# A change to a kernel

A Trainium2 kernel in raw Bass. Each change is traced through the code before it is run; then its result is given, and at the end why.

## The inputs

From the reference program:

~~~python
D_MODEL = 1024
BATCH = 1
SEQ = 256
DEPTH = 1
HEAD_DIM = 64
DSA_HEADS = 16
DSA_KV_DIM = 64
IDX_HEADS = 8
IDX_DIM = 32
DSA_TOPK = 256
NSA_HEADS = 16
NSA_KV_HEADS = 2
NSA_GROUP = NSA_HEADS // NSA_KV_HEADS
CMP_BLOCK = 32
CMP_STRIDE = 16
SEL_BLOCK = 64
SEL_TOPN = 4
WINDOW = 512
SSD_INNER = 2 * D_MODEL
SSD_HEAD_DIM = 64
SSD_HEADS = SSD_INNER // SSD_HEAD_DIM
SSD_GROUPS = 4
SSD_HPG = SSD_HEADS // SSD_GROUPS
SSD_STATE = 128
SSD_CONV_DIM = SSD_INNER + 2 * SSD_GROUPS * SSD_STATE
CONV_WIDTH = 4
SSD_CHUNK = 128
D_FF = 4 * D_MODEL
Q_BLOCK = 128
EPS = 1e-6
NEG = -1e30
IN_SPLITS = (DSA_HEADS * HEAD_DIM, DSA_KV_DIM, DSA_KV_DIM, IDX_HEADS * IDX_DIM, IDX_DIM, IDX_HEADS,
             NSA_HEADS * HEAD_DIM, 6 * NSA_KV_HEADS * HEAD_DIM, 3 * NSA_HEADS,
             SSD_INNER, SSD_CONV_DIM, SSD_HEADS, 3 * D_MODEL)
D_IN = sum(IN_SPLITS)
DEPTH_2 = 2
EPS_RMS = 1e-6
EPS_LN = 1e-5
W_CONV = D_MODEL
CONV_K = 31
W_POOL = D_MODEL
POOL_WINDOWS = (2, 4, 8, 16)
def setup_inputs(seed=0):
    out = dict(first_inputs(seed))
    for name, value in second_inputs(seed + 1).items():
        if name != "x":
            out[name + "_2"] = value
    return out
def setup_inputs(seed=0):
    import zlib
    import numpy as np
    out = dict(_drawn_inputs(seed))
    spreads = {}
    factors = {'dsa_q_norm': 8.0,
     'dsa_k_norm': 8.0,
     'nsa_q_norm': 8.0,
     'nsa_k_norm': 8.0,
     'nsa_cmp_pos': 8.0,
     'ssd_conv_b': 3.809,
     'ssd_d': 6.833,
     'ssd_norm_g': 5.202,
     'norm2_g': 3.207,
     'norm_even_2': 7.798,
     'conv_a_b_2': 61.642,
     'ln_a_g_2': 64.0,
     'ln_a_b_2': 64.0,
     'pool_b_2': 31.372,
     'pool_scale_2': 2.826,
     'norm_odd_2': 39.04,
     'conv_c_b_2': 36.08,
     'b_rg_2': 195.674,
     'b_ig_2': 64.0,
     'final_norm_2': 23.088}
    for name, (base, spread) in spreads.items():
        noise = np.random.default_rng([zlib.crc32(name.encode()), seed]).standard_normal(out[name].shape)
        drawn = base * np.exp(spread * noise) if base else spread * noise
        out[name] = jnp.asarray(drawn.astype(out[name].dtype))
    for name, factor in factors.items():
        out[name] = (out[name] * factor).astype(out[name].dtype)
    return out
~~~

## The kernel

This version passes the check below. Parts that the changes do not touch are left out, as marked.

~~~python
from contextlib import ExitStack
import concourse.bass as bass
from concourse import mybir
F32 = mybir.dt.float32
F32R = mybir.dt.float32r
ALU = mybir.AluOpType
ACT = mybir.ActivationFunctionType
AX = mybir.AxisListType
P = 128
S = 256
NT = S // P
D = 1024
KD = D // P
HD = 64
NEG = -1e30
MARK = -3e38
TOPK = 64
SCALE = HD ** -0.5
N_CMP = 15
SSD_H = 32
FFC = 4 * D // P
LRU_H = 12
CONV_K = 31
WINDOWS = (2, 4, 8, 16)
RING = 5
HIS = 3
AHEAD = 2
TOK = 408
TOK_IW, TOK_NG, TOK_DT, TOK_DV, TOK_VS, TOK_VW = 0, 8, 56, 88, 152, 280
COLUMNS = [("norm1", 8), ("dq_g", 1), ("dk_g", 1), ("nq_g", 1), ("nk_g", 3), ("cmp_pos", 64),
# ... lines 31 to 34 left out
AT, _n = {}, 0
for _name, _w in COLUMNS:
    AT[_name] = _n
    _n += _w
NCOLS = _n
PHASES = [("iq", 2, 8), ("ik", 1, 8), ("dk", 1, 8), ("kc", 1, 8), ("vc", 1, 8), ("ks", 1, 8), ("kw", 1, 8),
# ... lines 41 to 44 left out
ON_VECTOR = {"br_dsa", "br_nsa", "br_ssd", "ff1", "xr"}
TOKENS = {"w_out": 4, "ff2": 16, "even_yb": 4, "even_ya": 4, "odd_out": 6}
TOKEN_TAG = {"w_out": "mix", "ff2": "ff", "even_yb": "yb", "even_ya": "ya", "odd_out": "ly"}
CLOSES = {1: "w_out", 2: "ff2", 3: "even_ya", 4: "odd_out"}
ON_POOL = {"ly": 9, "ya": 6}
TWICE = {"xbc", "sz", "a_gate", "b_gate", "gate", "pool"}
LATE_TAG = {"iq": "h0u", "ik": "h0u", "dk": "h0u", "kc": "h0u", "vc": "h0u", "ks": "h0u", "kw": "h0u", "val_glu": "h2u"}
HEAD = [("job", "iq", 0), ("job", "iq", 1), ("job", "ik", 0), ("job", "dk", 0), ("job", "kc", 0), ("job", "vc", 0),
        ("job", "ks", 0), ("job", "kw", 0)]
LATE = HEAD + [("job", "val_glu", j) for j in range(6)]
GAIN = {"h0u": "norm1", "y": "ssd_g", "h1": "norm2", "h2u": "even_g", "h3u": "odd_g"}
TURNED = {"h1": 1, "h2u": 2, "h3u": 3}
HF_ROUND = {0: 0, 2: 1, 3: 2}
PLAIN = {"b_val", "pool"}
XT, HH, HL, DQ, NQ, SZ, XB, MGA, MGB, XD = 0, 8, 16, 24, 32, 40, 56, 80, 88, 96
KCP, DK, KC, VC, KS, KW = 40, 44, 45, 46, 47, 48
WTOK, HF0 = 56, 69
WCMP = 80
RL, IDX = 96, 100
IQ, IKZ = 112, 114
XW, HST = 112, 116
HF = 116
FFH, FFL, FFR, FFS = 24, 56, 88, 92
UB, VA, TA, AC, GA, GB, BV, DP, YA, YB, YAL, YBL, SQ = 24, 33, 41, 49, 57, 65, 73, 82, 90, 98, 106, 33, 114
XC, U2, WG, H3L, GG, LA, W1, H3H, LYH, LYL = 24, 36, 48, 84, 60, 72, 96, 108, 36, 72
ARENA = 124
def opening(steps):
    out, at = [], 0
# ... lines 73 to 83 left out
def schedule():
    out = []
    jobs = {name: [("job", name, i) for i in range(n)] for name, n, _ in PHASES}
    def token_parts(name):
        n = TOKENS[name]
        return [(u, t) for u in range(n) for t in range(NT)]
    def residual(q, tag=None):
        name, n = CLOSES[q], TOKENS[CLOSES[q]]
        for half in range(2):
            for u, t in token_parts(name):
                out.append(("tm", name, half, u, t))
                if half == 1 and u == 0 and tag:
                    out.append(("xt", q, 0, t))
                    if t == 1:
                        for c in range(4):
                            out.extend([("split", tag, c), ("lo", tag, c)])
                        if q > 1:
                            out.extend([("xcopy", q, 0), ("xcopy", q, 1)])
                if half == 1 and (u, t) == (n - 1, 1) and tag:
                    out.append(("xt", q, 1, 0))
                if u == n - 1:
                    out.extend([("res", name, half, t)])
                    if not tag:
                        out.append(("xg", half, t))
                    if tag is None or (half, t) != (1, 1):
                        out.append(("sq", q, half, t))
                    if not tag and half == 0:
                        out.append(("pre", t))
                    if not tag and half == 1:
                        out.append(("fin", t))
        if not tag:
            return
        out.append(("xt", q, 1, 1))
        for c in range(4, 8):
            out.extend([("split", tag, c), ("lo", tag, c)])
        out.append(("sq", q, 1, 1))
        if q > 1:
            out.extend([("xcopy", q, 2), ("xcopy", q, 3), ("stat", q)])
        else:
            out.append(("stat", q))
# ... lines 124 to 188 left out
    at = 0
# ... lines 190 to 221 left out
    even_yb = []
    for half in range(2):
# ... lines 224 to 232 left out
    conv = 0
    order = first + a_gate + jobs["b_gate"] + pool
    for n, job in enumerate(order):
# ... lines 236 to 250 left out
        if n >= 5 and (n < 24 or n < 38 and n % 4 < 3):
            out.append(("econv", conv))
            conv += 1
            if conv in (7, 15, 23):
                out += [("ebias", conv // 8 * 2 + 2), ("ebias", conv // 8 * 2 + 3)]
            if conv in (11, 19, 27):
                out += [("lnm", conv // 8 * 2 - 2), ("lnm", conv // 8 * 2 - 1)]
        if job[1] == "b_val" and job[2] < 7:
            out.append(("winsum", job[2]))
        elif job == jobs["b_gate"][2]:
            out.append(("winsum", 7))
        elif job[1] == "pool":
            if job[2] >= 2:
                out.append(("split", "yb", job[2] - 2))
    out += [("econv", 30), ("econv", 31), ("split", "yb", 6), ("split", "yb", 7)]
    assert conv == 30
    out += sum(even_yb[0:3], []) + [("lnm", 6), ("lnm", 7)] + [("lns", c) for c in range(8)] + [("lsq", c) for c in range(8)]
    out += even_yb[3] + [("lnv",)]
    for c in range(8):
        out += (even_yb[4 + c // 3] if c % 3 == 0 else []) + [("lnout", c)]
        if c >= 2:
            out.append(("split", "ya", c - 2))
    out += [("split", "ya", 6), ("split", "ya", 7)] + even_yb[7]
    residual(3, "h3u")
    for j in range(12):
        out.append(jobs["xr"][j])
        if j == 1:
            out += [("bcast", 3), ("spread", 3)]
        if j > 0:
# ... lines 280 to 320 left out
def psum_tenants(steps):
    turns = {"proj": [], "score": [], "turn": [], "pv": [], "mean": []}
    where = {}
    def add(group, key, readers):
        where[key] = (group, len(turns[group]))
        turns[group].append(readers)
    for s in steps:
# ... lines 328 to 337 left out
        elif k in ("tok", "cmp_mm", "idx", "st"):
            add("score", s, "A")
        elif k in ("sA", "pA", "cbt"):
# ... lines 341 to 348 left out
        elif k in ("vcmp", "pT", "sB", "btr"):
# ... lines 350 to 354 left out
        elif k == "uB":
            add("pv", s, "D")
        elif k in ("norm", "acum", "ynorm"):
            add("mean", s, "A")
        elif k == "qsq":
            add("pv", s, "A")
        elif k == "lns" and s[1] == 0:
            add("mean", ("ln",), "D")
        elif k == "lnv":
            add("mean", s, "A")
    return where, turns
def program(nc, x_t, x_tok, w_stream, w_tok, w_cmp, w_rgi, cols, rows, g_rows, out):
    steps = schedule()
    where, turns = psum_tenants(steps)
    slots = {"proj": 3, "score": 2, "turn": 1, "pv": 1, "mean": 1}
    blocks, first, unit_at = {}, {}, {}
    at, milestone, used, filled_at = 0, 0, {}, {}
# ... lines 372 to 393 left out
    with ExitStack() as ctx:
        def sb(name, shape):
            return ctx.enter_context(nc.sbuf_tensor(name, shape, F32))
        def psum(name, shape):
            return ctx.enter_context(nc.psum_tensor(name, shape, F32))
        sems = {}
        def sem(name):
            if name not in sems:
                sems[name] = ctx.enter_context(nc.semaphore(name))
            return sems[name]
        def under(name, shape, back):
            return nc.alloc_sbuf_tensor_at(name, shape, F32R, offset=nc.sbuf_base - back)
# ... lines 406 to 409 left out
        ring_hi = ctx.enter_context(nc.sbuf_tensor("ring_hi", [P, HIS, 8, P], F32R))
        par = sb("par", [P, NCOLS])
# ... lines 412 to 417 left out
        root = sb("root", [P, 2, S])
# ... lines 419 to 434 left out
        ident = sb("ident", [P, P])
        ones = sb("ones", [P, P])
        mean_d = sb("mean_d", [P, P])
# ... lines 438 to 442 left out
        small = sb("small", [P, 64])
        gates = sb("gates", [P, NT, 48])
        sp = sb("sp", [P, 6, 76])
        dta = sb("dta", [P, 64])
        ea = sb("ea", [P, 32])
        ac = sb("ac", [P, 96])
        dec = sb("dec", [P, 32])
        half = sb("half", [P, 180])
        m8 = sb("m8", [P, 8])
        srow = sb("srow", [P, 4, 8])
        crow = row[:, 0:48].rearrange("p (r h) -> p r h", r=3)
        g_row = kk_s[:, :, :, :].rearrange("p t a s -> p (t a s)")
        diag = root[:, 0, :].rearrange("p (t n) -> p t n", t=NT)
        wtmp = kk_w[:, :, :, :].rearrange("p a b s -> p a (b s)")[:, :, 0:272]
        bank = {"proj": [psum(f"p_proj{i}", [P, 512]) for i in range(3)],
                "score": [psum(f"p_score{i}", [P, 512]) for i in range(2)],
                "turn": [psum("p_turn", [P, 512])]}
# ... lines 460 to 462 left out
        rin = bank["mean"][0][:, S:2 * S]
        filled = {g: sem(f"{g}_filled") for g in turns}
        gate_reads = [sum("D" in r for r in turns["proj"][:where[s][1] + 1]) for s in steps
                      if s[0] == "job" and s[1] in ("sz", "a_gate", "b_gate", "gate")]
        read = {(g, e): sem(f"{g}_read_{'act' if e == 'A' else 'dve'}") for g in turns for e in "AD"}
        w_in = [sem(f"w_in{i}") for i in range(RING)]
        def A(c, n=1):
            return arena[:, c, :] if n == 1 else arena[:, c:c + n, :]
        def R(c):
            return arena_r[c // 4][:, c % 4, :]
        def flat(c, n):
            return arena[:, c:c + n, :].rearrange("p c s -> p (c s)")
# ... lines 475 to 483 left out
        def col(name, i=0):
            return par[:, AT[name] + i:AT[name] + i + 1]
        def gate_of(j):
            if j < 16:
                return A((MGA if j < 8 else MGB) + j % 8)
            return [kk_w[:, 0, 0, :], kk_w[:, 0, 1, :], kk_w[:, 1, 0, :], kk_w[:, 1, 1, :],
                    caus[:, 0, :], caus[:, 1, :], sqb[:, 1, :], root[:, 1, :]][j - 16]
        def ln_gate(c):
            return (bank["score"] + bank["turn"] + bank["pv"])[c % 4][:, 0:S]
        def lru_sum(h):
            at = (bank["turn"] + bank["pv"] + bank["score"])[h // 2 % 4]
            return at[:, S * (h % 2):S * (h % 2) + S]
        def slot(key):
            g, n = where[key]
            return bank[g][n % slots[g]][:, 0:256 if g == "mean" else 512]
        def turn(key):
            return where[key][1]
        def x_at(half, t):
            return sbuf_s[:, 2 * t + half, :]
        def turned(q, c):
            return slot(("xT", q, 2 * (c // 4) + c % 2))[:, S * (c // 2 % 2):S * (c // 2 % 2) + S]
        def stat(q, what, n=1, at=0):
            k = 8 * q + {"sum": 0, "mean": 4, "inv": 6}[what] + at
            return small[:, k:k + n]
        def out_at(half, t):
            return flat(HF + 4 * t + 2 * half, 2)
        def readers_done(eng, key):
            g, n = where[key]
            prev = n - slots[g]
            if prev >= 0:
                for e in turns[g][prev]:
                    eng.wait_ge(read[g, e], sum(e in r for r in turns[g][:prev + 1]))
        def was_read(eng, key, reader="A"):
            g, n = where[key]
            eng.wait_ge(read[g, reader], sum(reader in r for r in turns[g][:n + 1]))
        parts = {"h0u": (lambda c: A(XT + c), lambda c: R(DQ + c), lambda c: R(NQ + c), None, "G"),
                 "y": (lambda c: A(XB + c), lambda c: R(SZ + c), lambda c: R(XB + c), None, "G"),
# ... lines 521 to 533 left out
        def source_count(tag, c):
            return c + 1 + (8 * HF_ROUND[int(tag[1])] if tag[0] == "h" else 0)
# ... lines 536 to 540 left out
        def on_gpsimd(u):
            if unit_of[u] in ("br_dsa", "dq", "nq", "val_glu", "b_gate", "a_gate", "even_yb", "xr"):
                return True
            if unit_of[u] == "iq":
                return hi_turn[u] == 1
            if unit_of[u] in ("xbc", "gate"):
                return hi_turn[u] % 3 > 0
            return hi_turn[u] % 2 == 0
# ... lines 549 to 552 left out
        def remainder(eng, u):
            eng.wait_ge(sem("w_hi_ready"), hi_turn[u])
            return eng.tensor_tensor(ring_lo[:, u % RING, :, :].rearrange("p k n -> p (k n)"),
                                     ring[:, u % RING, :, :].rearrange("p k n -> p (k n)"),
                                     ring_hi[:, hi_slot[u], :, :].rearrange("p k n -> p (k n)").bitcast(F32),
                                     ALU.subtract)
        def part_remainder(eng, tag, c):
            src, hi, lo, _, _ = parts[tag]
            eng.wait_ge(sem(f"hi_{tag}"), c + 1)
            return eng.tensor_tensor(lo(c), src(c), hi(c).bitcast(F32), ALU.subtract)
        qn = [(A(DK), S, 52), (A(KS), S, 54), (A(KW), S, 55),
              (kcr[:, 0, :, :].rearrange("p g n -> p (g n)"), 64, 53)]
        def soft(i):
            if i < 16:
                return i // 8, i % 8, kk_d[:, :, :], DQ, dmask, TOK_DV, None
            u, kind = (i - 16) // 2, (i - 16) % 2
            t, c = u // 8, u % 8
            g = c // 4
            kk = (kk_w if kind else kk_s)[:, g, :, :]
            return t, c, kk, NQ, caus, (TOK_VW if kind else TOK_VS) + 64 * g, kind + 1
        CONSTS, ZEROS, IKZ_ZEROS = 5 + 4 * 16, 21, 17
        SMALL_ZEROS = 14
        block = ctx.enter_context(nc.Block())
        @block.sync
        def _(sp_eng):
            sp_eng.dma_start(par[:, :], cols).then_inc(sem("par_in"), 16)
            for u in range(n_units):
                if u == 1:
# ... lines 581 to 592 left out
                if u == unit_at["even_ya", 1, 1]:
                    sp_eng.wait_ge(sem("yaf_ready"), 8)
                    sp_eng.dma_start(flat(WG, 12), w_rgi).then_inc(sem("wrgi_in"), 16)
                sp_eng.dma_start(ring[:, u % RING, :, :].rearrange("p k n -> p (k n)"),
# ... lines 597 to 606 left out
            def note(semaphore):
                n = str(semaphore.name)
                counts[n] = counts.get(n, 0) + 1
                last[:] = [semaphore, counts[n]]
            def settle():
                if last:
                    pool.wait_ge(*last)
                    last.clear()
            def link(ins):
                ins.then_inc(sem("pool_chain"), 1)
                note(sem("pool_chain"))
                settle()
            n = [0]
            def const(ins):
                ins.then_inc(consts, 1)
                note(consts)
                n[0] += 1
# ... lines 624 to 717 left out
        def _(act):
            act.dma_start(row[:, :], rows).then_inc(sem("row_in"), 16)
            counts, last = {}, []
            def note(semaphore):
                n = str(semaphore.name)
                counts[n] = counts.get(n, 0) + 1
                last[:] = [semaphore, counts[n]]
            def settle():
                if last:
                    act.wait_ge(*last)
                    last.clear()
            def link(ins):
                ins.then_inc(sem("act_chain"), 1)
                note(sem("act_chain"))
                settle()
            def take(key):
                act.wait_ge(filled[where[key][0]], turn(key) + 1)
                return slot(key)
# ... lines 736 to 738 left out
            for s in steps:
# ... lines 740 to 774 left out
                                   bias=stat(4, "mean", 1, t), scale=1.0 / D).then_inc(sem("rms_ready"), 1); note(sem("rms_ready"))
# ... lines 776 to 817 left out
                elif k == "vcmp":
                    ps = take(s)
                    for b in range(2):
                        for g in range(2):
                            for h in range(2):
                                r = 32 * (2 * b + h)
                                ins = act.activation(vcl[r:r + N_CMP, 2 * b + g, 64 * h:64 * h + 64],
                                                     ps[32 * g:32 * g + N_CMP, 0:64], ACT.Copy)
                    ins.then_inc(read["turn", "A"], 1); note(read["turn", "A"])
                elif k == "qroot":
                    ps = take(s)
# ... lines 829 to 835 left out
                elif k == "pT":
                    act.activation(pct[:, s[1], :], take(s), ACT.Copy).then_inc(read["turn", "A"], 1)
                elif k == "sE":
                    i = s[1]
# ... lines 840 to 847 left out
                elif k == "sB":
# ... lines 849 to 853 left out
                    act.activation(sbuf_t[:, i % 2, 0:256 * (t + 1)], ps[:, 0:256 * (t + 1)], ACT.Copy)\
                        .then_inc(read["turn", "A"], 1); note(read["turn", "A"])
                elif k == "sC" and s in where:
                    i = s[1]
                    t, c, _, q, _, _, _ = soft(i)
                    act.wait_ge(sem("pv_done"), i + 1)
                    act.activation(A(q + c)[:, P * t:P * t + P], slot(s)[:, 0:P], ACT.Copy)\
                        .then_inc(read["pv", "A"], 1); note(read["pv", "A"])
                elif k == "xsilu":
                    j = s[1]
                    was_read(act, ("job", "xbc", j), "D")
                    if j >= 1:
                        act.wait_ge(sem("silu_done"), j)
                    act.activation(xth, A(XB + j), ACT.Tanh).then_inc(sem("xtanh"), 1); note(sem("xtanh"))
                elif k == "btr":
                    ps = take(s)
                    act.activation(bmt[:, :, :].rearrange("p g n -> p (g n)"), ps, ACT.Copy)\
                        .then_inc(read["turn", "A"], 1); note(read["turn", "A"])
                elif k == "st":
                    g = s[1]
# ... lines 874 to 926 left out
                    else:
                        ins = act.activation(hi(c), src(c), ACT.Copy)
                    ins.then_inc(sem(f"hi_{tag}"), 1); note(sem(f"hi_{tag}"))
                elif k == "ynorm":
                    ps = take(s)
                    act.activation(root[:, 0, :], ps, ACT.Sqrt, bias=small[:, 3:4], scale=0.5).then_inc(read["mean", "A"], 1); note(read["mean", "A"])
                elif k == "lsq":
                    c = s[1]
                    act.wait_ge(sem("lsub"), c + 1)
                    act.activation(A(SQ + c), A(AC + c), ACT.Square).then_inc(sem("lsq_ready"), 1); note(sem("lsq_ready"))
                elif k == "lnv":
                    ps = take(s)
                    act.activation(root[:, 0, :], ps, ACT.Sqrt, bias=small[:, 1:2]).then_inc(read["mean", "A"], 1); note(read["mean", "A"])
                elif k == "lnout":
                    c = s[1]
                    act.wait_ge(sem("ln_z"), c + 1)
                    if c >= 4:
                        act.wait_ge(sem("yaf_ready"), c - 3)
                    act.activation(ln_gate(c), A(AC + c), ACT.Tanh, bias=half[:, 8 + c:9 + c], scale=2.0)\
                        .then_inc(sem("ln_tanh"), 1); note(sem("ln_tanh"))
                elif k == "uroot":
                    h = s[1]
                    act.wait_ge(sem("u_ready"), h + 1)
                    act.activation(A(U2 + h), A(U2 + h), ACT.Sqrt).then_inc(sem("usqrt"), 1); note(sem("usqrt"))
                elif k == "ysq":
                    c = s[1]
# ... lines 953 to 955 left out
                    if c >= 3:
                        act.wait_ge(sem("ysum_done"), c - 2)
                    act.activation(th[:, c % 3, :], A(XB + c), ACT.Square).then_inc(sem("ysq_ready"), 1); note(sem("ysq_ready"))
                elif k == "ffsq":
                    j = s[1]
                    was_read(act, ("job", "ff1", j), "D")
                    if j >= 4:
                        act.wait_ge(sem("lo_ff"), j - 3)
                    act.activation(A(FFS + j % 4), A(FFR + j % 4), ACT.Square).then_inc(sem("ffs_ready"), 1); note(sem("ffs_ready"))
                elif k == "nsq":
                    _, q, c = s
                    act.wait_ge(sem(f"x_in{c - c % 2}"), 16)
                    act.activation(A(HF0 + c), A(XT + c), ACT.Square).then_inc(sem("sq_ready"), 1); note(sem("sq_ready"))
                elif k == "ebias":
                    c = s[1]
# ... lines 971 to 977 left out
                elif k == "wcopy":
# ... lines 979 to 982 left out
                    if m < 2:
                        act.wait_ge(sem("yaf_ready"), 8)
                    if m >= 4:
                        act.wait_ge(sem("lyf_ready"), 2 * m - 6)
# ... lines 987 to 1001 left out
                elif k == "job" and s[1] not in ON_VECTOR:
# ... lines 1003 to 1022 left out
                    elif name in ("dq", "nq"):
                        n = j if name == "dq" else 8 + j
                        act.activation(A((DQ if name == "dq" else NQ) + j), ps, ACT.Copy)
                        if n >= 2:
                            act.wait_ge(sem("qm_done"), n - 1)
                        act.activation(sqb[:, n % 2, :], ps, ACT.Square).then_inc(done, 1); note(done)
                    elif name == "xbc":
                        act.activation(A(XB + j), ps, ACT.Identity, scale=half[:, 64 + 4 * j + 3:65 + 4 * j + 3],
                                       bias=col("ssd_cb", j)).then_inc(done, 1); note(done)
                    elif name == "mg":
                        if j >= 16:
                            was_read(act, ("sA", 47), "D")
                        act.activation(gate_of(j), ps, ACT.Tanh, scale=0.5).then_inc(done, 1); note(done)
                    elif name == "val_glu":
                        c = j // 2
                        if j % 2 == 0:
                            act.activation(A(VA + c), ps, ACT.Copy, scale=0.5).then_inc(done, 1); note(done)
                        else:
                            act.activation(ps, ps, ACT.Tanh, scale=0.5).then_inc(done, 1); note(done)
                    elif name == "b_val":
                        if j == 0:
# ... lines 1044 to 1046 left out
                    elif name in ("sz", "a_gate", "b_gate", "gate"):
                        b = ths[0]
                        ths[0] += 1
                        if b >= 3:
                            act.wait_ge(read["proj", "D"], gate_reads[b - 3])
                        act.activation(th[:, b % 3, :], ps, ACT.Tanh, scale=0.5).then_inc(done, 1); note(done)
        @block.vector
        def _(dve):
            counts, last = {}, []
            def note(semaphore):
                n = str(semaphore.name)
                counts[n] = counts.get(n, 0) + 1
                last[:] = [semaphore, counts[n]]
            def settle():
                if last:
                    dve.wait_ge(*last)
                    last.clear()
            def link(ins):
                ins.then_inc(sem("dve_chain"), 1)
                note(sem("dve_chain"))
                settle()
            def pair(ins):
                ins.then_inc(sem("dve_chain"), 1)
                note(sem("dve_chain"))
                dve.wait_ge(sem("dve_chain"), counts[str(sem("dve_chain").name)] - 1)
            def take(key):
                dve.wait_ge(filled[where[key][0]], turn(key) + 1)
                return slot(key)
            zeros = [0]
            def fill(ap, value):
                dve.memset(ap, value).then_inc(sem("zeros"), 1)
                note(sem("zeros"))
                zeros[0] += 1
# ... lines 1080 to 1096 left out
            for s in steps:
# ... lines 1098 to 1116 left out
                    dve.tensor_tensor(stat(q, "mean", 2), first_half, second_half, ALU.add)\
# ... lines 1118 to 1120 left out
                        link(dve.tensor_scalar(stat(q, "mean", 2), stat(q, "mean", 2), 1.0 / D, 1e-6, ALU.mult, ALU.add))
# ... lines 1122 to 1126 left out
                            dve.tensor_scalar(diag[:, t, :], ident[:, :], stat(q, "mean", 1, t), None, ALU.mult)\
# ... lines 1128 to 1135 left out
                        .then_inc(sem("dve_chain"), 1); note(sem("dve_chain"))
# ... lines 1137 to 1139 left out
                    dve.tensor_scalar(stat(4, "mean", 1, t), stat(4, "sum", 1, 2 * t), 1.0 / D, 1e-6, ALU.mult, ALU.add)\
                        .then_inc(sem("pre_ready"), 1); note(sem("pre_ready"))
                elif k == "fin":
                    t = s[1]
                    dve.wait_ge(sem("rms_ready"), 3 + t)
                    dve.reciprocal(stat(4, "mean", 1, t), stat(4, "inv", 1, t)).then_inc(sem("rinv_ready"), 1); note(sem("rinv_ready"))
                    settle()
                    dve.tensor_scalar(out_at(1, t), out_at(1, t), stat(4, "mean", 1, t), None, ALU.mult)\
                        .then_inc(sem("out_dve"), 1); note(sem("out_dve"))
                elif k == "halves":
                    dve.wait_ge(sem("par_in"), 16)
                    link(dve.tensor_scalar(half[:, 0:8], par[:, AT["ln_g"]:AT["ln_g"] + 8], 0.25, None, ALU.mult))
                    link(dve.tensor_scalar(half[:, 8:16], par[:, AT["ln_g"] + 8:AT["ln_g"] + 16], 0.5, None, ALU.mult))
                    link(dve.tensor_scalar(half[:, 172:180], par[:, AT["ln_g"] + 8:AT["ln_g"] + 16], 0.25, None,
                                           ALU.mult))
                    link(dve.tensor_scalar(half[:, 16:40], par[:, AT["b_rg"]:AT["b_rg"] + 24], 0.5, None, ALU.mult))
                    link(dve.tensor_scalar(half[:, 64:160], par[:, AT["ssd_cw"]:AT["ssd_cw"] + 96], 0.5, None,
                                           ALU.mult))
                    link(dve.tensor_scalar(par[:, AT["ssd_cb"]:AT["ssd_cb"] + 24],
# ... lines 1159 to 1408 left out
                elif k == "xtr":
# ... lines 1410 to 1412 left out
                    dve.tensor_tensor(
                        xd[t][:, 512 * q:512 * q + 512].rearrange("p (h e) -> p h e", h=8),
                        ps[:, :].rearrange("p (h e) -> p h e", h=8),
                        sp[:, 5, 32 * t + 8 * q:32 * t + 8 * q + 8].unsqueeze(2).to_broadcast([P, 8, 64]),
                        ALU.mult).then_inc(read["turn", "D"], 1); note(read["turn", "D"])
                elif k == "cbt":
                    ps = take(s).rearrange("p (g i) -> p g i", g=4)
# ... lines 1420 to 1422 left out
                elif k == "uB":
# ... lines 1424 to 1435 left out
                    for cc in range(2):
                        c = 2 * hq + cc
                        ins = dve.tensor_tensor(A(XB + c)[:, P * t:P * t + P], ps[:, P * cc:P * cc + P],
                                                A(SZ + c)[:, P * t:P * t + P], ALU.mult)
                    ins.then_inc(read["pv", "D"], 1); note(read["pv", "D"])
                elif k == "ynorm":
                    was_read(dve, s)
# ... lines 1443 to 1451 left out
                elif k == "econv":
# ... lines 1453 to 1464 left out
                    for tap in range(4 * eighth + (eighth == 0), min(4 * eighth + 4, CONV_K)):
                        if tap == CONV_K - 1:
                            settle()
                        for cc in (c, c + 1):
# ... lines 1469 to 1471 left out
                                                           scalar=col("even_cw", CONV_K * cc + tap), in1=acc,
                                                           op0=ALU.mult, op1=ALU.add)
                            if tap < CONV_K - 1:
                                pair(ins)
                            else:
                                ins.then_inc(sem("econv_done"), 1); note(sem("econv_done"))
                elif k == "lns":
                    c = s[1]
                    dve.tensor_tensor(A(AC + c), A(AC + c), take(("ln",)), ALU.subtract)\
                        .then_inc(sem("lsub"), 1); note(sem("lsub"))
                    if c == 7:
                        settle()
                        dve.nop().then_inc(read["mean", "D"], 1); note(read["mean", "D"])
                elif k == "lnv":
                    was_read(dve, s)
                    link(dve.reciprocal(rin, root[:, 0, :]))
                    for c in range(8):
                        dve.scalar_tensor_tensor(out=A(AC + c), in0=A(AC + c), scalar=half[:, c:c + 1], in1=rin,
                                                 op0=ALU.mult, op1=ALU.mult).then_inc(sem("ln_z"), 1); note(sem("ln_z"))
                elif k == "lnout":
                    c = s[1]
                    dve.wait_ge(sem("ln_tanh"), c + 1)
                    link(dve.scalar_tensor_tensor(out=ln_gate(c), in0=ln_gate(c), scalar=1.0, in1=A(GA + c),
                                                  op0=ALU.add, op1=ALU.mult))
                    dve.scalar_tensor_tensor(out=A(SQ + c), in0=A(AC + c), scalar=half[:, 172 + c:173 + c],
                                             in1=ln_gate(c), op0=ALU.add, op1=ALU.mult)\
                        .then_inc(sem("yaf_ready"), 1); note(sem("yaf_ready"))
                elif k == "lw":
                    h = s[1]
                    was_read(dve, ("rgi", h))
                    ig = slot(("rgi", h))[:, S:2 * S]
                    link(dve.scalar_tensor_tensor(out=ig, in0=ig, scalar=1.0, in1=A(XC + h), op0=ALU.add, op1=ALU.mult))
# ... lines 1504 to 1554 left out
        def _(pe):
            pe.wait_ge(sem("zeros"), SMALL_ZEROS)
            seen = set()
            for s in steps:
# ... lines 1559 to 1681 left out
                elif k == "pT":
# ... lines 1683 to 1685 left out
                    for m in range(4):
                        mm = pe.transpose(slot(s)[:, P * m:P * m + P],
                                          pc[:, 4 * m:4 * m + 4, :].rearrange("p h n -> p (h n)"), ident[:, :])
                    mm.then_inc(filled["turn"], 1)
                elif k == "sA":
                    i = s[1]
# ... lines 1692 to 1701 left out
                elif k == "sB":
# ... lines 1703 to 1706 left out
                    for kt in range(t + 1):
                        for h in range(2):
                            n = 2 * kt + h
                            mm = pe.transpose(slot(s)[:, P * n:P * n + P],
                                              sbuf_s[:, i % 4, 256 * h + P * kt:256 * h + P * kt + P], ident[:, :])
                    mm.then_inc(filled["turn"], 1)
                elif k == "sC":
                    i = s[1]
# ... lines 1715 to 1731 left out
                elif k == "xtr":
# ... lines 1733 to 1737 left out
                    for m in range(4):
                        mm = pe.transpose(slot(s)[:, P * m:P * m + P], A(XB + 4 * q + m)[:, P * t:P * t + P],
                                          ident[:, :])
                    mm.then_inc(filled["turn"], 1)
                elif k == "btr":
                    readers_done(pe, s)
                    for g in range(4):
                        mm = pe.transpose(slot(s)[:, P * g:P * g + P], A(XB + 16 + g)[:, 0:P], ident[:, :])
                    mm.then_inc(filled["turn"], 1)
                elif k == "cbt":
                    t = s[1]
# ... lines 1749 to 1786 left out
                elif k == "ysum":
                    c = s[1]
                    key = ("ynorm",)
                    if c == 0:
                        readers_done(pe, key)
                    pe.wait_ge(sem("ysq_ready"), c + 1)
                    pe.matmul(slot(key), mean_d[:, :], th[:, c % 3, :], start=(c == 0), stop=(c == 15),
                              skip_group_check=True).then_inc(filled["mean"] if c == 15 else sem("ysum_done"), 1)
                elif k == "lnm":
                    c = s[1]
                    key = ("ln",)
                    if c == 0:
                        readers_done(pe, key)
                    pe.wait_ge(sem("econv_done"), c + 1)
                    mm = pe.matmul(slot(key), mean_d[:, :], A(AC + c), start=(c == 0), stop=(c == 7),
                                   skip_group_check=True)
                    if c == 7:
                        mm.then_inc(filled["mean"], 1)
                elif k == "lnv":
                    readers_done(pe, s)
                    for c in range(8):
                        pe.wait_ge(sem("lsq_ready"), c + 1)
                        mm = pe.matmul(slot(s), mean_d[:, :], A(SQ + c), start=(c == 0), stop=(c == 7))
                    mm.then_inc(filled["mean"], 1)
                elif k == "rgi":
                    h = s[1]
                    readers_done(pe, s)
                    pe.wait_ge(sem("wrgi_in"), 16)
                    was_read(pe, ("job", "xr", h), "D")
                    for m in range(2):
# ... lines 1817 to 1861 left out
def kernel(**inputs):
# ... lines 1863 to 1870 left out
    def tiles(m):
        K, N = m.shape
        return m.reshape(K // 128, 128, N // 128, 128).transpose(2, 0, 1, 3)
# ... lines 1874 to 1902 left out
    def chunks(v):
        return v.reshape(-1, 128).T
    def twice(v):
        return np.concatenate([v, v]).reshape(128, 1)
# ... lines 1907 to 1930 left out
    aps = [nc.dram_tensor(k, v.shape, mybir.dt.from_np(v.dtype), kind="ExternalInput").ap() for k, v in arrays.items()]
    out = nc.dram_tensor("out_t", (128, 2, 1024), F32, kind="ExternalOutput").ap()
# ... lines 1933 to 1937 left out
~~~

## The check

Each version is built for the chip and then run in the instruction-level simulator with its race detector on. The run must end, and the outputs must be finite and agree with the reference within bounds. A version can fail by a data race, a semaphore race, a deadlock, NaN or inf, wrong values, a read of memory that it has not written, or a refusal by the build. The simulator fills memory that was never written with NaN and refuses most reads of bytes that still belong to an earlier tile. The race detector takes semaphore waits and drains, with what follows from them, as order. Queue order serves between TensorE's matmuls and transposes, except in the row-tile case below; on another engine it does not order a compute instruction's write after an earlier compute instruction's read, whatever the distance. It also counts as data races, when nothing orders them, two engines on one PSUM bank and 32-partition quadrant, reads included; two matmuls from different row tiles of one tiling mode into one bank and quadrant; and two Pool instructions in which different Q7 cores both read or both write the same 16 partitions, the cores being counted from each operand's start partition. A wait on an engine's compute instruction covers its earlier compute instructions. Most reads of SBUF or PSUM bytes last written under another tensor's name are refused, padding included.

## Change 1, to the kernel above

~~~diff
--- before.py
+++ after.py
@@ -254,7 +254,9 @@
             if conv in (7, 15, 23):
                 out += [("ebias", conv // 8 * 2 + 2), ("ebias", conv // 8 * 2 + 3)]
             if conv in (11, 19, 27):
-                out += [("lnm", conv // 8 * 2 - 2), ("lnm", conv // 8 * 2 - 1)]
+                out.append(("lt", conv // 8 - 1))
+            if conv in (13, 21, 29):
+                out.append(("lst", conv // 8 - 1))
         if job[1] == "b_val" and job[2] < 7:
             out.append(("winsum", job[2]))
         elif job == jobs["b_gate"][2]:
@@ -264,13 +266,14 @@
                 out.append(("split", "yb", job[2] - 2))
     out += [("econv", 30), ("econv", 31), ("split", "yb", 6), ("split", "yb", 7)]
     assert conv == 30
-    out += sum(even_yb[0:3], []) + [("lnm", 6), ("lnm", 7)] + [("lns", c) for c in range(8)] + [("lsq", c) for c in range(8)]
-    out += even_yb[3] + [("lnv",)]
+    out += even_yb[0] + even_yb[1] + even_yb[2][0:1] + [("lt", 3), ("lst", 3), ("lroot",)] + even_yb[2][1:]
+    out += even_yb[3][0:2] + [("lz", b) for b in range(4)] + [("lb", 0), ("lb", 1)] + even_yb[4][0:1]
+    out += [("lb", 2), ("lb", 3)] + even_yb[3][2:] + even_yb[4][1:]
     for c in range(8):
-        out += (even_yb[4 + c // 3] if c % 3 == 0 else []) + [("lnout", c)]
-        if c >= 2:
-            out.append(("split", "ya", c - 2))
-    out += [("split", "ya", 6), ("split", "ya", 7)] + even_yb[7]
+        out += (even_yb[5 + c // 3] if c % 3 == 0 and c < 6 else []) + [("lnout", c)]
+        if c >= 1:
+            out.append(("split", "ya", c - 1))
+    out += [("split", "ya", 7)] + even_yb[7]
     residual(3, "h3u")
     for j in range(12):
         out.append(jobs["xr"][j])
@@ -358,10 +361,6 @@
             add("mean", s, "A")
         elif k == "qsq":
             add("pv", s, "A")
-        elif k == "lns" and s[1] == 0:
-            add("mean", ("ln",), "D")
-        elif k == "lnv":
-            add("mean", s, "A")
     return where, turns
 def program(nc, x_t, x_tok, w_stream, w_tok, w_cmp, w_rgi, cols, rows, g_rows, out):
     steps = schedule()
@@ -447,7 +446,8 @@
         ea = sb("ea", [P, 32])
         ac = sb("ac", [P, 96])
         dec = sb("dec", [P, 32])
-        half = sb("half", [P, 180])
+        half = sb("half", [P, 188])
+        lnst = sb("lnst", [P, 60])
         m8 = sb("m8", [P, 8])
         srow = sb("srow", [P, 4, 8])
         crow = row[:, 0:48].rearrange("p (r h) -> p r h", r=3)
@@ -488,8 +488,13 @@
                 return A((MGA if j < 8 else MGB) + j % 8)
             return [kk_w[:, 0, 0, :], kk_w[:, 0, 1, :], kk_w[:, 1, 0, :], kk_w[:, 1, 1, :],
                     caus[:, 0, :], caus[:, 1, :], sqb[:, 1, :], root[:, 1, :]][j - 16]
+        def ln_bank(b):
+            return (bank["score"] + bank["turn"] + bank["pv"])[b]
         def ln_gate(c):
-            return (bank["score"] + bank["turn"] + bank["pv"])[c % 4][:, 0:S]
+            return ln_bank(c % 4)[:, S * (c // 4):S * (c // 4) + S]
+        ln_parts = lnst[:, 0:48].rearrange("p (t b n) -> p t b n", t=NT, b=4)
+        ln_mv = lnst[:, 48:52].rearrange("p (t n) -> p t n", t=NT)
+        ln_rs, ln_shift = lnst[:, 52:54], lnst[:, 54:56]
         def lru_sum(h):
             at = (bank["turn"] + bank["pv"] + bank["score"])[h // 2 % 4]
             return at[:, S * (h % 2):S * (h % 2) + S]
@@ -930,19 +935,25 @@
                 elif k == "ynorm":
                     ps = take(s)
                     act.activation(root[:, 0, :], ps, ACT.Sqrt, bias=small[:, 3:4], scale=0.5).then_inc(read["mean", "A"], 1); note(read["mean", "A"])
-                elif k == "lsq":
-                    c = s[1]
-                    act.wait_ge(sem("lsub"), c + 1)
-                    act.activation(A(SQ + c), A(AC + c), ACT.Square).then_inc(sem("lsq_ready"), 1); note(sem("lsq_ready"))
-                elif k == "lnv":
-                    ps = take(s)
-                    act.activation(root[:, 0, :], ps, ACT.Sqrt, bias=small[:, 1:2]).then_inc(read["mean", "A"], 1); note(read["mean", "A"])
+                elif k == "lroot":
+                    act.preload_act_table(ACT.Sqrt)
+                    act.wait_ge(sem("ln_var"), 1)
+                    act.activation(ln_rs, ln_mv[:, :, 1], ACT.Sqrt, bias=small[:, 1:2]).then_inc(sem("ln_root"), 1); note(sem("ln_root"))
+                    act.preload_act_table(ACT.Tanh)
+                elif k == "lz" and s[1] % 2 == 0:
+                    b = s[1]
+                    act.wait_ge(sem("ln_scale"), 2)
+                    for t in range(NT):
+                        ins = act.activation(A(AC + 2 * b + t), ln_bank(b)[:, S * t:S * t + S], ACT.Identity,
+                                             bias=ln_shift[:, t:t + 1], scale=ln_rs[:, t:t + 1])
+                    ins.then_inc(sem("lz_act"), 1); note(sem("lz_act"))
                 elif k == "lnout":
                     c = s[1]
-                    act.wait_ge(sem("ln_z"), c + 1)
+                    act.wait_ge(sem("lb_done"), 2 if c < 2 else c // 2 + 1 if c < 4 else 4)
                     if c >= 4:
                         act.wait_ge(sem("yaf_ready"), c - 3)
-                    act.activation(ln_gate(c), A(AC + c), ACT.Tanh, bias=half[:, 8 + c:9 + c], scale=2.0)\
+                    act.activation(A(AC + c), ln_gate(c), ACT.Identity, bias=half[:, 172 + c:173 + c], scale=half[:, c:c + 1])
+                    act.activation(ln_gate(c), ln_gate(c), ACT.Tanh, bias=half[:, 8 + c:9 + c], scale=half[:, 180 + c:181 + c])\
                         .then_inc(sem("ln_tanh"), 1); note(sem("ln_tanh"))
                 elif k == "uroot":
                     h = s[1]
@@ -1149,6 +1160,7 @@
                 elif k == "halves":
                     dve.wait_ge(sem("par_in"), 16)
                     link(dve.tensor_scalar(half[:, 0:8], par[:, AT["ln_g"]:AT["ln_g"] + 8], 0.25, None, ALU.mult))
+                    link(dve.tensor_scalar(half[:, 180:188], par[:, AT["ln_g"]:AT["ln_g"] + 8], 0.5, None, ALU.mult))
                     link(dve.tensor_scalar(half[:, 8:16], par[:, AT["ln_g"] + 8:AT["ln_g"] + 16], 0.5, None, ALU.mult))
                     link(dve.tensor_scalar(half[:, 172:180], par[:, AT["ln_g"] + 8:AT["ln_g"] + 16], 0.25, None,
                                            ALU.mult))
@@ -1475,26 +1487,35 @@
                                 pair(ins)
                             else:
                                 ins.then_inc(sem("econv_done"), 1); note(sem("econv_done"))
-                elif k == "lns":
-                    c = s[1]
-                    dve.tensor_tensor(A(AC + c), A(AC + c), take(("ln",)), ALU.subtract)\
-                        .then_inc(sem("lsub"), 1); note(sem("lsub"))
-                    if c == 7:
-                        settle()
-                        dve.nop().then_inc(read["mean", "D"], 1); note(read["mean", "D"])
-                elif k == "lnv":
-                    was_read(dve, s)
-                    link(dve.reciprocal(rin, root[:, 0, :]))
-                    for c in range(8):
-                        dve.scalar_tensor_tensor(out=A(AC + c), in0=A(AC + c), scalar=half[:, c:c + 1], in1=rin,
-                                                 op0=ALU.mult, op1=ALU.mult).then_inc(sem("ln_z"), 1); note(sem("ln_z"))
+                elif k == "lst":
+                    b = s[1]
+                    dve.wait_ge(sem("lt_done"), b + 1)
+                    for t in range(NT):
+                        ins = dve.bn_stats(ln_parts[:, t, b, :], ln_bank(b)[:, S * t:S * t + S])
+                    link(ins)
+                elif k == "lroot":
+                    for t in range(NT):
+                        ins = dve.bn_aggr(ln_mv[:, t, :], ln_parts[:, t, :, :].rearrange("p b n -> p (b n)"))
+                    ins.then_inc(sem("ln_var"), 1); note(sem("ln_var"))
+                    dve.wait_ge(sem("ln_root"), 1)
+                    link(dve.reciprocal(ln_rs, ln_rs))
+                    for t in range(NT):
+                        dve.scalar_tensor_tensor(out=ln_shift[:, t:t + 1], in0=ln_mv[:, t, 0:1], scalar=small[:, 2:3],
+                                                 in1=ln_rs[:, t:t + 1], op0=ALU.mult, op1=ALU.mult)\
+                            .then_inc(sem("ln_scale"), 1); note(sem("ln_scale"))
+                elif k == "lz" and s[1] % 2 == 1:
+                    b = s[1]
+                    dve.wait_ge(sem("ln_scale"), 2)
+                    for t in range(NT):
+                        ins = dve.tensor_scalar(A(AC + 2 * b + t), ln_bank(b)[:, S * t:S * t + S], ln_rs[:, t:t + 1],
+                                                ln_shift[:, t:t + 1], ALU.mult, ALU.add)
+                    ins.then_inc(sem("lz_dve"), 1); note(sem("lz_dve"))
                 elif k == "lnout":
                     c = s[1]
                     dve.wait_ge(sem("ln_tanh"), c + 1)
                     link(dve.scalar_tensor_tensor(out=ln_gate(c), in0=ln_gate(c), scalar=1.0, in1=A(GA + c),
                                                   op0=ALU.add, op1=ALU.mult))
-                    dve.scalar_tensor_tensor(out=A(SQ + c), in0=A(AC + c), scalar=half[:, 172 + c:173 + c],
-                                             in1=ln_gate(c), op0=ALU.add, op1=ALU.mult)\
+                    dve.tensor_tensor(A(SQ + c), A(AC + c), ln_gate(c), ALU.mult)\
                         .then_inc(sem("yaf_ready"), 1); note(sem("yaf_ready"))
                 elif k == "lw":
                     h = s[1]
@@ -1792,22 +1813,23 @@
                     pe.wait_ge(sem("ysq_ready"), c + 1)
                     pe.matmul(slot(key), mean_d[:, :], th[:, c % 3, :], start=(c == 0), stop=(c == 15),
                               skip_group_check=True).then_inc(filled["mean"] if c == 15 else sem("ysum_done"), 1)
-                elif k == "lnm":
-                    c = s[1]
-                    key = ("ln",)
-                    if c == 0:
-                        readers_done(pe, key)
-                    pe.wait_ge(sem("econv_done"), c + 1)
-                    mm = pe.matmul(slot(key), mean_d[:, :], A(AC + c), start=(c == 0), stop=(c == 7),
-                                   skip_group_check=True)
-                    if c == 7:
-                        mm.then_inc(filled["mean"], 1)
-                elif k == "lnv":
-                    readers_done(pe, s)
-                    for c in range(8):
-                        pe.wait_ge(sem("lsq_ready"), c + 1)
-                        mm = pe.matmul(slot(s), mean_d[:, :], A(SQ + c), start=(c == 0), stop=(c == 7))
-                    mm.then_inc(filled["mean"], 1)
+                elif k == "lt":
+                    b = s[1]
+                    pe.wait_ge(sem("econv_done"), 2 * b + 2)
+                    for t in range(NT):
+                        for m in range(2):
+                            at = S * t + P * m
+                            mm = pe.transpose(ln_bank(b)[:, at:at + P], A(AC + 2 * b + m)[:, P * t:P * t + P], ident[:, :])
+                    mm.then_inc(sem("lt_done"), 1)
+                elif k == "lb":
+                    b = s[1]
+                    pe.wait_ge(sem("lz_act"), min(b + 1, 2))
+                    pe.wait_ge(sem("lz_dve"), min(b + 1, 2))
+                    for t in range(NT):
+                        for m in range(2):
+                            mm = pe.transpose(ln_gate(2 * b + m)[:, P * t:P * t + P], A(AC + 2 * b + t)[:, P * m:P * m + P],
+                                              ident[:, :])
+                    mm.then_inc(sem("lb_done"), 1)
                 elif k == "rgi":
                     h = s[1]
                     readers_done(pe, s)
~~~

### Trace

1. Hunks in order.
- Schedule, conv part: `lnm` pairs become `("lt", 0..2)` at conv 11, 19, 27 and `("lst", 0..2)` at conv 13, 21, 29.
- Schedule, tail: `lt 3`, `lst 3`, `lroot`, `lz 0..3`, `lb 0..3` and `lnout 0..7` between pieces of `even_yb`; `split ya` lags by one.
- `psum_tenants`: two tenants of `mean` go.
- Buffers: `half` grows from 180 to 188, `lnst` [P, 60] is new. This is 272 bytes a partition.
- `ln_gate(c)` now takes both halves of four banks (score0, score1, turn, pv); `ln_bank` names them whole.
- ScalarE: `lroot`, even `lz`, and `lnout` with two activations. VectorE: a `halves` line, `lst`, `lroot`, odd `lz`, a shorter `lnout`. TensorE: `lt` and `lb`.

2. `lt` and `lst`. `lt(b)` waits `econv_done >= 2*b+2`, so b=0 waits 2, b=1 waits 4, b=3 waits 8. It reads AC+2b and AC+2b+1 and writes four 128-column blocks at 0, 128, 256 and 384: one full 2 KiB bank. `lst(b)` waits `lt_done >= b+1` before reading that bank, and the next `lt` writes another bank, so PE and VectorE do not meet there. The tenants of the four banks before conv 11 are in left-out lines; nothing printed shows a live one.

3. Statistics. Each `bn_stats` reads 256 columns and writes six values at `ln_parts[:, t, b, :]`; four banks give 24 values per t, 48 in all. `link(ins)` waits on the second one, and a wait covers earlier instructions of that engine. `bn_aggr` writes `ln_mv`, columns 48 to 51, before `ln_var`. ScalarE waits `ln_var` 1, writes `ln_rs`, and VectorE waits `ln_root` 1 before the reciprocal, which is linked. Each `ln_shift` column raises `ln_scale`, total 2. All bytes of `lnst` read here are written first. `small[:, 2:3]` must hold the sign; its filling is left out, so its value is not judged.

4. `lz`. It writes AC+2b+t, which PE read in `lt(b)`. Could the write pass the read? `ln_scale >= 2` follows `lst(3)`, which waited `lt_done >= 4`, so all PE reads are over. ScalarE takes b=0 and 2, VectorE b=1 and 3, each on its own bank. Closed.

5. `lb`. b=0 waits `lz_act >= 1` and `lz_dve >= 1`: banks 0 and 1 have been read, and AC+0, AC+1 are ready. It writes `ln_gate(0)` and `ln_gate(1)`, the low halves of banks 0 and 1. b=1 waits 2 and 2, then writes banks 2 and 3 from AC+2 and AC+3, which VectorE wrote in `lz 1`. b=2 reads AC+4 and AC+5 and writes the high halves of banks 0 and 1; b=3 does so in banks 2 and 3. The reads and the old bank contents are covered by those waits.

6. Bank use between `lb` and `lnout`. ScalarE waits `lb_done >= 2` for c=0 to 3, and 4 for c=4 to 7. For c=0 it touches bank 0, while `lb 2` (which would raise the count to 3) writes bank 0's high half. The Trainium skill's page "PSUM — Partial Sum Buffer" says that disjoint columns of one bank and quadrant still collide. The printed wait does not order `lb 2` before `lnout 0`. Between them stand `even_yb[3][2:]`, `even_yb[4][1:]` and `even_yb[5]`, and ScalarE's weight preparation may wait on PE there; those lines are left out. So this is a possible collision, not a certain one.

7. `lnout` on ScalarE. The two instructions stand together:
`act.activation(A(AC + c), ln_gate(c), ACT.Identity, ...)`
`act.activation(ln_gate(c), ln_gate(c), ACT.Tanh, ...)`.
For c=0 the first reads score0, columns 0 to 255; the second overwrites those same columns. Is the write ordered after the earlier read? The first carries no `then_inc`, no `note`, and no `settle()` or `wait_ge` follows it. The check states that queue order on an engine other than TensorE does not order a write after an earlier read. A `settle()` at the head of a step, even if present in left-out lines, would fall before both. The waits on `lb_done` and `yaf_ready` also precede both. Nothing between the two can close it, and it recurs for c=4 at columns 256 to 511 of bank 0 and for c=7 in pv. The old code had one activation here, so the pair is new. This is a data race on every schedule.

8. The rest of `lnout`. VectorE waits `ln_tanh >= c+1`, which covers the earlier Identity too, so its read of AC+c is sound. The gate product is linked before `tensor_tensor` writes SQ+c. Arithmetic: Identity gives 0.25·g·z + 0.25·b and Tanh takes 0.5·g·z + 0.5·b, with `half[:, 180:188]` filled in `halves`; the formula matches the old one. `lnout(4)` waits `yaf_ready >= 1`, so VectorE has left bank 0.

9. Removed parts. `lsub`, `lsq_ready` and `ln_z` lose producer and consumer together. Both `mean` tenants leave `psum_tenants` and their fills and reads leave the engines, so the counts stay consistent. SQ+c now has one writer, after a chain through PE and ScalarE.

10. Weighing. The unordered overwrite of `ln_gate(c)` by Tanh, right behind the Identity that reads it, is certain from the printed lines. The bank overlap of step 6 would add a fault of the same class. The values, shapes and semaphore counts otherwise hold as far as printed. The race detector is expected to stop at the first `lnout` at the latest.

Verdict before the run: it fails with a data race (chance of passing: 8 in 100).

### Result

The version passed the check.

## Why change 1 passed

A near version failed with a data race:

~~~text
PsumBankConflict: PSUM bank conflict (core 0): DVE READ(p_score0) and the earlier Activation WRITE(p_score0) both use PSUM bank 3, partitions 0-31, and nothing orders them: the earlier instruction is Activation instruction #931 and engine DVE is only synchronized with Activation instructions through #929.
Prior Instruction I-3688 : ACT Activation out=[dt.float32@p_score0_set+256:[[512, 128], [1, 256]]] in=[dt.float32@p_score0_set+256:[[512, 128], [1, 256]], dt.float32@half_set+9:[[188, 128], [1, 1]], dt.float32@half_set+181:[[188, 128], [1, 1]], 0] func=ActivationFunctionType.Tanh  update:S[ln_tanh]++1
[cut]
~~~

From that version to this one:

~~~diff
--- before.py
+++ after.py
@@ -492,5 +492,5 @@
             return (bank["score"] + bank["turn"] + bank["pv"])[b]
         def ln_gate(c):
-            return ln_bank(c // 2)[:, S * (c % 2):S * (c % 2) + S]
+            return ln_bank(c % 4)[:, S * (c // 4):S * (c // 4) + S]
         ln_parts = lnst[:, 0:48].rearrange("p (t b n) -> p t b n", t=NT, b=4)
         ln_mv = lnst[:, 48:52].rearrange("p (t n) -> p t n", t=NT)
@@ -950,5 +950,7 @@
                 elif k == "lnout":
                     c = s[1]
-                    act.wait_ge(sem("lb_done"), c // 2 + 1)
+                    act.wait_ge(sem("lb_done"), 2 if c < 2 else c // 2 + 1 if c < 4 else 4)
+                    if c >= 4:
+                        act.wait_ge(sem("yaf_ready"), c - 3)
                     act.activation(A(AC + c), ln_gate(c), ACT.Identity, bias=half[:, 172 + c:173 + c], scale=half[:, c:c + 1])
                     act.activation(ln_gate(c), ln_gate(c), ACT.Tanh, bias=half[:, 8 + c:9 + c], scale=half[:, 180 + c:181 + c])\
@@ -1822,9 +1824,10 @@
                 elif k == "lb":
                     b = s[1]
-                    pe.wait_ge(sem("lz_act" if b % 2 == 0 else "lz_dve"), b // 2 + 1)
+                    pe.wait_ge(sem("lz_act"), min(b + 1, 2))
+                    pe.wait_ge(sem("lz_dve"), min(b + 1, 2))
                     for t in range(NT):
                         for m in range(2):
-                            at = S * m + P * t
-                            mm = pe.transpose(ln_bank(b)[:, at:at + P], A(AC + 2 * b + t)[:, P * m:P * m + P], ident[:, :])
+                            mm = pe.transpose(ln_gate(2 * b + m)[:, P * t:P * t + P], A(AC + 2 * b + t)[:, P * m:P * m + P],
+                                              ident[:, :])
                     mm.then_inc(sem("lb_done"), 1)
                 elif k == "rgi":
~~~

The place most easily broken is the shared PSUM bank. ScalarE and VectorE both work on `ln_gate(c)`, and two engines on one bank and quadrant must be ordered even at disjoint columns; the check and the Trainium skill's PSUM page both say so.

The near version put gates 0 and 1 in one bank (`c // 2`). Its message names a ScalarE Tanh writing `p_score0+256` with `half+9` and `half+181`, so c=1, and a VectorE read of `p_score0`, likely c=0's product. VectorE had waited only through #929, likely c=0's Tanh; #931 was unordered.

Now `ln_bank(c % 4)` puts gates 0 to 3 in four banks. ScalarE returns to bank 0 for gate 4 only after `act.wait_ge(sem("yaf_ready"), c - 3)`, a wait for 1, raised by VectorE's last use of gate 0. Gate 7 waits for 4, raised by gate 3. `lb` writes the same layout and waits for both `lz` readers.

The Identity and in-place Tanh pair was accepted; why is not shown. `lb 2` against the first `lnout` is likely ordered by work between them; the printed `lb_done` wait of 2 does not order it.

On a chip. No chip run of this version is shown, and a pass in the simulator leaves that open.

The trace in hindsight. Step 7 went wrong. It called the pair `act.activation(A(AC + c), ln_gate(c), ACT.Identity, ...)` and the in-place Tanh a race on every schedule. It applied the check's sentence on a write after an earlier read without weighing that the Tanh reads the very elements it overwrites, element for element, behind the Identity on one ScalarE queue, which the skill calls strict FIFO. Likely that is why the detector accepts it; no run isolates it. The near version has the same pair and its report is about VectorE instead.

Step 10 leaned on that finding as certain. Step 6 recounted correctly: c=0 to 3 wait for `lb_done` 2, and `lb 2` shares banks 0 and 1. It was rightly left as possible; the passing run met no such conflict. Step 8 had the closing line, `yaf_ready >= 1` before `lnout(4)`, but gave it one sentence instead of treating bank reuse as the main risk.

To carry over. When two PSUM tiles share a bank and two engines alternate over them, check that the wait before the second tile's use covers the other engine's last access to the first. An in-place ScalarE instruction right behind a ScalarE read of the same elements was accepted here and should not be called a certain race.
